# A change to a kernel

A Trainium2 kernel in raw Bass. Each change is traced through the code before it is run; then its result is given, and at the end why.

## The inputs

From the reference program:

~~~python
D_MODEL = 1024
BATCH = 1
SEQ = 1024
DEPTH = 1
N_META = 16
MIX_WIDTH = D_MODEL
ATTN_WIDTH = MIX_WIDTH // 2
POOL_WIDTH = MIX_WIDTH - ATTN_WIDTH
ATTN_HEAD_DIM = 64
ATTN_HEADS = ATTN_WIDTH // (2 * ATTN_HEAD_DIM)
ATTN_VALUE_DIM = 2 * ATTN_HEAD_DIM
POOL_WINDOWS = (2, 4, 8, 16)
POOL_GROUPS = len(POOL_WINDOWS)
POOL_GROUP_DIM = POOL_WIDTH // POOL_GROUPS
IN_WIDTH = 3 * ATTN_WIDTH + POOL_WIDTH
N_EXPERTS = 16
EXPERT_CAPACITY_FACTOR = 2
D_FF = 2048
ROPE_THETA = 10000.0
Q_BLOCK = 128
EPS = 1e-6
kernel_name = "hymba_diffattn_pool_ecmoe_block"
_drawn_inputs = setup_inputs
def setup_inputs(seed: int = 0) -> dict:
    key = jax.random.key(seed)
    ks = jax.random.split(key, 20)
    f32 = jnp.float32
    nrm = lambda k, shape, s: jax.random.normal(k, shape, f32) * s
    gain = lambda k, shape: 1.0 + 0.01 * jax.random.normal(k, shape, f32)
    return {
        "x": nrm(ks[0], (BATCH, SEQ, D_MODEL), 1.0),
        "meta_tokens": nrm(ks[1], (N_META, D_MODEL), 1.0),
        "ln1_g": gain(ks[2], (DEPTH, D_MODEL)),
        "w_in": nrm(ks[3], (DEPTH, D_MODEL, IN_WIDTH), D_MODEL ** -0.5),
        "q_norm_g": gain(ks[4], (DEPTH, ATTN_HEAD_DIM)),
        "k_norm_g": gain(ks[5], (DEPTH, ATTN_HEAD_DIM)),
        "lambda_q1": nrm(ks[6], (DEPTH, ATTN_HEAD_DIM), 0.1),
        "lambda_k1": nrm(ks[7], (DEPTH, ATTN_HEAD_DIM), 0.1),
        "lambda_q2": nrm(ks[8], (DEPTH, ATTN_HEAD_DIM), 0.1),
        "lambda_k2": nrm(ks[9], (DEPTH, ATTN_HEAD_DIM), 0.1),
        "subln_g": gain(ks[10], (DEPTH, ATTN_VALUE_DIM)),
        "pool_w": nrm(ks[11], (DEPTH, POOL_GROUPS, POOL_GROUP_DIM, POOL_GROUP_DIM), POOL_GROUP_DIM ** -0.5),
        "pool_scale": gain(ks[12], (DEPTH, POOL_WIDTH)),
        "w_out": nrm(ks[13], (DEPTH, MIX_WIDTH, D_MODEL), MIX_WIDTH ** -0.5),
        "ln2_g": gain(ks[14], (DEPTH, D_MODEL)),
        "w_router": nrm(ks[15], (DEPTH, D_MODEL, N_EXPERTS), D_MODEL ** -0.5),
        "w_gate": nrm(ks[16], (DEPTH, N_EXPERTS, D_MODEL, D_FF), D_MODEL ** -0.5),
        "w_up": nrm(ks[17], (DEPTH, N_EXPERTS, D_MODEL, D_FF), D_MODEL ** -0.5),
        "w_down": nrm(ks[18], (DEPTH, N_EXPERTS, D_FF, D_MODEL), D_FF ** -0.5),
    }
def setup_inputs(seed=0):
    import zlib
    import numpy as np
    out = dict(_drawn_inputs(seed))
    spreads = {}
    factors = {'ln1_g': 4.781,
     'q_norm_g': 8.0,
     'k_norm_g': 7.616,
     'lambda_q1': 11.607,
     'lambda_k2': 22.328,
     'subln_g': 64.0,
     'pool_scale': 21.987,
     'ln2_g': 18.195}
    for name, (base, spread) in spreads.items():
        noise = np.random.default_rng([zlib.crc32(name.encode()), seed]).standard_normal(out[name].shape)
        drawn = base * np.exp(spread * noise) if base else spread * noise
        out[name] = __import__('jax').numpy.asarray(drawn.astype(out[name].dtype))
    for name, factor in factors.items():
        out[name] = (out[name] * factor).astype(out[name].dtype)
    return out
~~~

## The kernel

This version passes the check below. Parts that the changes do not touch are left out, as marked.

~~~python
from contextlib import ExitStack
import numpy as np
import concourse.bass as bass
from concourse import mybir
F32 = mybir.dt.float32
F32R = mybir.dt.float32r
BF16 = mybir.dt.bfloat16
U32 = mybir.dt.uint32
I32 = mybir.dt.int32
ACT = mybir.ActivationFunctionType
ALU = mybir.AluOpType
AX = mybir.AxisListType
P = 128
D = 1024
SEQ = 1024
META = 16
L = SEQ + META
KD = D // P
NT = -(-L // P)
HEADS = 4
DH = 64
DV = 2 * DH
GROUPS = 4
# ... lines 24 to 26 left out
CAP = 2 * L // E
# ... lines 28 to 31 left out
ROWS = [min(P, L - P * t) for t in range(NT)]
CHUNK3 = [(3 * P * c, sum(ROWS[3 * c:3 * c + 3])) for c in range(NT // 3)]
OFF = (0, 348, 694)
WID = (348, 346, 346)
CHS, CHW = 346, 348
LS = 3 * CHW
KEY0 = [OFF[c] + P * j for c in range(3) for j in range(3)]
KEYS = [(P, P, WID[c] - 2 * P)[j] for c in range(3) for j in range(3)]
KPOS = [CHW * c + OFF[c] - CHS * c + P * j for c in range(3) for j in range(3)]
PADW = 8
LP = L + 2 * PADW
ROUNDS = -(-CAP // 8)
SLOT = 8 * 512
FT = FF // P
RAW, CUT = 4, 3
CG, CD = FF // 256, D // 256
CH = CG + CD
TILES = 2 * CH
SMALL = 204160
# ... lines 51 to 56 stand in the diff
C_SIN = C_COS + L
C_END = C_SIN + L
def constants():
    c = np.zeros((P, C_END), np.float32)
    p = np.arange(P)
    c[p, C_ID + p] = 1.0
    c[:, C_BLK:C_BLK + P] = (p[:, None] // DH == p[None, :] // DH) / DH
    c[:, C_ONE:C_ONE + P] = 1.0 / DV
    t = np.arange(L)
    for g, w in enumerate(WINDOWS):
        count = np.minimum(t + w // 2, L) - np.maximum(t - w // 2, 0)
# ... lines 68 to 73 left out
    c[:, C_COS:C_COS + L] = np.cos(ang)
    c[:, C_SIN:C_SIN + L] = np.sin(ang) * np.where(p % DH < half, -1.0, 1.0)[:, None]
    return c
def block_kernel(nc, x, meta_tokens, ln1_g, w_in, q_norm_g, k_norm_g, lambda_q1, lambda_k1,
                 lambda_q2, lambda_k2, subln_g, pool_w, pool_scale, w_out, ln2_g, w_router,
                 w_gate, w_up, w_down, consts, out):
    sums = nc.dram_tensor("sums", [L, D], F32, kind="Internal").ap()
    table = nc.dram_tensor("table", [L, D], F32, kind="Internal").ap()
    parts = nc.dram_tensor("parts", [2 * HEADS, 2, P, L], F32, kind="Internal").ap()
    ctx = ExitStack()
    with ctx:
        def sem(name):
            return ctx.enter_context(nc.semaphore(name))
# ... lines 87 to 93 stand in the diff
        v_lo = at("v_lo", 151680, [NT, HEADS * DV], F32R)
# ... lines 95 to 101 stand in the diff
        aT_hi = at("aT_hi", 170112, [NT, 3 * P], F32R)
        aT_lo = at("aT_lo", 183936, [NT, 3 * P], F32R)
        w_out_r = [at(f"w_out_r{i}", off, [SLOT]) for i, off in ((0, 24960), (1, 66304))]
        out_r = at("out_r", 133248, [9 * D])
        out_half = at("out_half", 201984, [512])
# ... lines 107 to 121 stand in the diff
        rt = [tmp_r[:, i * CHW:(i + 1) * CHW] for i in (5, 6)]
        ta = [tmp_r[:, 7 * CHW:8 * CHW], at("ta1", 200576, [CHW])[:, :]]
        tb = tmp_r[:, 8 * CHW:9 * CHW]
        whole = at("whole", 201984, [CHW])
# ... lines 126 to 132 stand in the diff
        hn = [cut(out_r, (4 + i) * D, D) for i in (0, 1)]
        hnT = [cut(out_r, (6 + i) * D, D, a=KD) for i in (0, 1)]
        g2 = out_r[:, 8 * D:9 * D]
        affT = trig_r[0:E, D:D + L]
        lgT = tmp_r[0:E, 0:NT * P]
        lg = cut(tmp_r, NT * P, NT * E, a=NT)
        mv, mif, mi = (tmp_r[0:E, at:at + 8 * ROUNDS] for at in (1500, 1700, 1900))
        mi = mi.bitcast(U32)
        raw = [at(f"raw{i}", i * 4 * SLOT, [SLOT]) for i in range(RAW)]
        w_hi = [at(f"w_hi{i}", (RAW + i) * 4 * SLOT, [SLOT], F32R) for i in range(CUT)]
        w_lo = [at(f"w_lo{i}", (RAW + CUT) * 4 * SLOT + i * 2 * SLOT, [SLOT], BF16) for i in range(CUT)]
        place = [(RAW + CUT) * 4 * SLOT + CUT * 2 * SLOT]
# ... lines 145 to 157 left out
        yT = next_at("yT", [KD, CAP])
        xg_r, xgx_r, y_r, yx_r = (next_at(n, [D]) for n in ("xg", "xgx", "y", "yx"))
# ... lines 160 to 162 left out
        def sb(name, shape, dt=F32):
            here = nc_rest[0]
            nc_rest[0] += -(-int(np.prod(shape[1:])) * 4 // 32) * 32
            return nc.alloc_sbuf_tensor_at(name, shape, dt, offset=base + here)
        cst = sb("cst", [P, C_COS])
        ident = cst[:, C_ID:C_ID + P]
        blk_mean = cst[:, C_BLK:C_BLK + P]
        dv_mean = cst[:, C_ONE:C_ONE + P]
# ... lines 171 to 177 stand in the diff
        lamv = sb("lamv", [P, 4, DH])
        lamj = sb("lamj", [P, DH])
        lam = sb("lam", [P, 5])
        eps = sb("eps", [P, 1])
        st = sb("st", [P, 4, NT])
        st2 = sb("st2", [P, 4, NT])
        mx = sb("mx", [P, 2, 2])
        nb = sb("nb", [P, 2, 2])
        zs = sb("zs", [P, 2, 4, 2])
        rl = sb("rl", [P, 2])
        sm = sb("sm", [P, 3, NT])
        idx = sb("idx", [P, 2, E], I32)
        gat = sb("gat", [P, 2, E])
        gidx = sb("gidx", [P, 2], I32)
        sidx = sb("sidx", [P, 2], I32)
        gcur = sb("gcur", [P, 2])
        PS = ctx.enter_context(nc.psum_tensor("PS", [P, 8, 512], F32))
        def two_banks(b, rows=P):
# ... lines 196 to 202 stand in the diff
        s_stk = [sem("s_stk0"), sem("s_stk1")]
        v_lo_ready = sem("v_lo_ready")
        eps_set, pad_set = sem("eps_set"), sem("pad_set")
        ssq, var_ready, std_ready, xs_ready, xtr, hT_ready = (
            sem(n) for n in ("ssq", "var_ready", "std_ready", "xs_ready", "xtr", "hT_ready"))
        proj_done, proj_taken, ms_done, sw_done, rt_ready, qk_ready, sq_ready = (
            sem(n) for n in ("proj_done", "proj_taken", "ms_done", "sw_done", "rt_ready", "qk_ready",
                             "sq_ready"))
        dve_chain, pool_chain, pads_set, win_ready, pool_d = (
            sem(n) for n in ("dve_chain", "pool_chain", "pads_set", "win_ready", "pool_d"))
        lam_dot, lam_exp, lam_ready = sem("lam_dot"), sem("lam_exp"), sem("lam_ready")
        scores, nb_ready, exp_done, diff_ready, tr_done, tr_hi, tr_lo = (
            sem(n) for n in ("scores", "nb_ready", "exp_done", "diff_ready", "tr_done", "tr_hi", "tr_lo"))
        cos_ready, hi_staged = sem("cos_ready"), sem("hi_staged")
        rl_ready, map1_ready = sem("rl_ready"), sem("map1_ready")
        pv_third, pool_done, pool_taken, half_done, b7_taken = (
            sem(n) for n in ("pv_third", "pool_done", "pool_taken", "half_done", "b7_taken"))
        osq, oms, ort, o_ready = sem("osq"), sem("oms"), sem("ort"), sem("o_ready")
        s_half, h_ready = sem("s_half"), sem("h_ready")
        s_hx, s_hp = [sem("s_hx0"), sem("s_hx1")], [sem("s_hp0"), sem("s_hp1")]
        wo_done, h2_ready, ssq2, var2, std2, hn_ready, hn_tr, hnT_ready, rout_done, lgT_ready = (
            sem(n) for n in ("wo_done", "h2_ready", "ssq2", "var2", "std2", "hn_ready", "hn_tr",
                             "hnT_ready", "rout_done", "lgT_ready"))
        s_sums, s_table = [sem("s_sums0"), sem("s_sums1")], [sem("s_table0"), sem("s_table1")]
        lg_tr, lg_sub, lg_exp, aff_ready, aff_tr, ids_ready, ids_tr, route_ready = (
            sem(n) for n in ("lg_tr", "lg_sub", "lg_exp", "aff_ready", "aff_tr", "ids_ready",
                             "ids_tr", "route_ready"))
        s_w = [[sem(f"s_w{i}{h}") for h in (0, 1)] for i in range(RAW)]
        gidx_set, s_gath, s_gathx, xg_tr, xh_ready, xl_ready = (
            sem(n) for n in ("gidx_set", "s_gath", "s_gathx", "xg_tr", "xh_ready", "xl_ready"))
        hi_ready, lo_ready, tile_done, part_ready, gu_ready, silu_ready, ahi_ready = (
            sem(n) for n in ("hi_ready", "lo_ready", "tile_done", "part_ready", "gu_ready", "silu_ready",
                             "ahi_ready"))
        a_pool, a_mul, a_dve, ypart_ready, y_ready, y_tr, y_taken, gcur_set = (
            sem(n) for n in ("a_pool", "a_mul", "a_dve", "ypart_ready", "y_ready", "y_tr", "y_taken", "gcur_set"))
        sidx_set, s_scat, s_scatx, s_out = (sem(n) for n in ("sidx_set", "s_scat", "s_scatx", "s_out"))
# ... lines 239 to 241 left out
        half_turns = {s: n for n, s in enumerate([s for s in range(3, TURNS) if s % 3 < 2][:2 * NT])}
# ... lines 243 to 250 left out
        LATE = 7
        def o_bank(j):
            return j % 6 if j < LATE else 7
        block = ctx.enter_context(nc.Block())
        @block.sync
# ... lines 256 to 261 stand in the diff
                else:
# ... lines 263 to 295 stand in the diff
            for n in range(2 * NT):
                t, half = n // 2, n % 2
                sp.wait_ge(b7_taken, b7_use["half", n] + 1)
                sp.dma_start(sums[P * t:P * t + ROWS[t], 512 * half:512 * half + 512], out_half[0:ROWS[t], :]
                             ).then_inc(s_half, 16)
            def load(e, c):
                one, s = bass.ds(e, 1), c % RAW
                for h in range(2):
                    if c < CG:
                        w = (w_gate, w_up)[h][0].rearrange("e (k p) f -> e p k f", p=P)
                        src = w[one, :, :, 256 * c:256 * c + 256]
                    else:
                        w = w_down[0].rearrange("e (k p) n -> e p k n", p=P)
                        src = w[one, :, 8 * h:8 * h + 8, 256 * (c - CG):256 * (c - CG) + 256]
                    sp.dma_start(raw[s][:, 2048 * h:2048 * h + 2048].rearrange("p (k n) -> p k n", k=8),
                                 src.rearrange("e p k n -> p (e k) n")).then_inc(s_w[s][h], 16)
# ... lines 312 to 320 left out
            sp.dma_start(g2, ln2_g[0, :].partition_broadcast(P)).then_inc(s_g2, 16)
            def load_hx(t):
# ... lines 323 to 328 left out
                else:
                    a = P * t - META
                    sp.dma_start(hx[b][0:ROWS[t], :], x[0, a:a + ROWS[t], :]).then_inc(s_hx[b], 16)
            def load_hp(t):
                if t >= 2:
                    sp.wait_ge(h_ready, t - 1)
                sp.dma_start(hp_r[t % 2][0:ROWS[t], :], sums[P * t:P * t + ROWS[t], :]).then_inc(s_hp[t % 2], 16)
# ... lines 336 to 356 left out
            sp.dma_start(out[0], sums[META:L, :]).then_inc(s_out, 16)
            sp.wait_ge(s_out, 16)
        @block.gpsimd
        def _(pool):
            steps = [0]
            def link(ins):
                steps[0] += 1
# ... lines 364 to 370 stand in the diff
            pool.wait_ge(pads_set, 2 * GROUPS)
            def windows(g):
                pool.wait_ge(proj_taken, G0 + 3 * (g + 1))
                src = pbuf[:, g, :]
                for lv in range(g + 1):
                    reach = 2 ** g - 2 ** lv if lv else 2 ** g - 1
                    lo, hi = PADW - reach, PADW + L + reach
# ... lines 378 to 380 left out
                    dst = lev[(g * (g + 1) // 2 + lv) % 2]
                    ins = pool.tensor_tensor(dst[:, lo:hi], src[:, lo - a:hi - a], src[:, lo + b:hi + b], ALU.add)
                    if lv < g:
                        link(ins)
                    src = dst
# ... lines 386 to 392 stand in the diff
                        pool.dma_start(stk[h % 2][at, m, 0:2, :],
                                     parts[2 * h, :, DH * m:DH * m + DH, :].rearrange("a p t -> p a t")).then_inc(s_stk[h % 2], 16)
                    pool.dma_start(stk[h % 2][at, :, 2, :],
                                 parts[2 * h + 1, half].rearrange("(m p) t -> p m t", m=2)).then_inc(s_stk[h % 2], 16)
            def cosines(i):
                W, at = WID[i % 3], slice(OFF[i % 3], OFF[i % 3] + WID[i % 3])
                pool.wait_ge(proj_taken, Q0 + i + 1)
                if i >= 2:
                    pool.wait_ge(qk_ready, i - 1)
                pool.tensor_tensor(ta[i % 2][:, 0:W], qg[i % 3][:, 0:W], cosT[:, at], ALU.mult).then_inc(cos_ready, 1)
            windows(0)
            pool.wait_ge(s_trig, 16)
            cosines(0)
            for i in range(6 * HEADS):
                W = WID[i % 3]
                if i + 1 < 6 * HEADS:
                    cosines(i + 1)
                pool.wait_ge(hi_staged, i + 1)
                if i:
                    pool.wait_ge(qk_ready, i)
                link(pool.tensor_tensor(whole[:, 0:W], ta[i % 2][:, 0:W], rt[i % 2][:, 0:W], ALU.mult))
                pool.tensor_tensor(stage[i % 2][:, 1, 0:W], whole[:, 0:W], stage[i % 2][:, 0, 0:W].bitcast(F32),
# ... lines 415 to 423 stand in the diff
            pool.wait_ge(scores, 4 * NT)
            load_heads(3)
            def gather(e):
                pool.tensor_copy(gidx[:, 0:1], idx[:, 0, bass.ds(e, 1)]).then_inc(gidx_set, 1)
                pool.tensor_copy(gidx[0:CAPX, 1:2], idx[0:CAPX, 1, bass.ds(e, 1)]).then_inc(gidx_set, 1)
# ... lines 429 to 455 left out
            def hidden(e, c, first=False):
# ... lines 457 to 460 left out
                pool.tensor_tensor(act_f[c % 2][:], silu[c % 2][:], up, ALU.mult).then_inc(a_pool, 1)
                pool.tensor_tensor(a_bf[:, 2 * c:2 * c + 2, :], silu[c % 2][:], up, ALU.mult).then_inc(a_pool, 1)
                pool.wait_ge(ahi_ready, CG * e + c + 1)
                pool.tensor_tensor(a_hl[:, 2 * c:2 * c + 2, CAP:2 * CAP], act_f[c % 2][:],
                                   a_hl[:, 2 * c:2 * c + 2, 0:CAP].bitcast(F32), ALU.subtract).then_inc(a_pool, 1)
# ... lines 466 to 485 left out
            pool.wait_ge(s_scatx, 16 * E)
        @block.scalar
        def _(act):
            act.wait_ge(eps_set, 1)
            def root1(t):
# ... lines 491 to 521 stand in the diff
                act.activation(sq[i % 2][:, 0:W], PS[:, bank, 0:W], ACT.Square).then_inc(sq_ready, 1)
# ... lines 523 to 529 stand in the diff
                if i >= 2:
                    act.wait_ge(qk_ready, i - 1)
                act.wait_ge(proj_taken, Q0 + i + 1)
                half = DH // 2
                for b in range(P // half):
                    src, dst = slice(half * b, half * b + half), slice(half * (b ^ 1), half * (b ^ 1) + half)
                    act.activation(qs_r[i % 2][dst, 0:W], qg[i % 3][src, 0:W], ACT.Copy).then_inc(sw_done, 1)
# ... lines 537 to 539 left out
            def exps(s, m):
                R = ROWS[s % NT]
# ... lines 542 to 555 left out
            def take_hi(s, b):
# ... lines 557 to 560 left out
                act.activation(aT_hi[:, 3 * b:3 * b + 3, col:col + R],
                               PS[:, 6, 0:3 * P].rearrange("p (n r) -> p n r", n=3)[:, :, 0:R], ACT.Copy).then_inc(tr_hi, 1)
            def take_pv(j):
# ... lines 564 to 566 left out
                act.activation(mixT[:, h, at:at + N], PS[:, 7, 0:N], ACT.Copy).then_inc(b7_taken, 1)
            def take_pool(n):
                g, c = n // 3, n % 3
                act.wait_ge(pool_done, n + 1)
                act.activation(mixT[:, HEADS + g, OFF[c]:OFF[c] + WID[c]], PS[:, n % 4, 0:WID[c]], ACT.Identity,
                               scale=psc[:, g:g + 1]).then_inc(pool_taken, 1)
            def take_half(n):
# ... lines 574 to 577 left out
                act.activation(out_half[0:R, :], PS[0:R, 7, :], ACT.Copy).then_inc(b7_taken, 1)
            for n in range(3 * GROUPS):
                take_pool(n)
            def square_o(j):
                at, W = CHUNK3[j // HEADS]
                if j >= 2:
                    act.wait_ge(oms, j - 1)
                act.activation(o_sq[j % 2][:, 0:W], mixT[:, j % HEADS, at:at + W], ACT.Square).then_inc(osq, 1)
            def root_o(j):
                W = CHUNK3[j // HEADS][1]
# ... lines 588 to 590 left out
                act.activation(o_rt[j % 2][:, 0:W], PS[:, o_bank(j), 0:W], ACT.Sqrt, bias=eps[:, 0:1]).then_inc(ort, 1)
            for i in (0, 1):
                act.wait_ge(s_stage[i], 16 * 3 * HEADS)
            for s in range(TURNS):
# ... lines 595 to 613 left out
                for j in early_subln.get(s, ()):
                    if j == 0:
                        act.wait_ge(b7_taken, b7_use["pv", 3 * (HEADS - 1)] + 1)
# ... lines 617 to 622 left out
            def take_hn(t):
# ... lines 624 to 627 left out
                act.activation(hnT[t % 2][:, :, 0:R], two_banks(4).rearrange("p (k r) -> p k r", k=KD)[:, :, 0:R],
                               ACT.Copy).then_inc(hnT_ready, 1)
            def take_logits(t):
                R = ROWS[t]
                act.wait_ge(rout_done, t + 1)
                act.activation(lgT[:, P * t:P * t + R], PS[0:E, 6, 0:R], ACT.Copy).then_inc(lgT_ready, 1)
            for t in range(NT):
# ... lines 635 to 645 left out
                act.activation(hn[b][0:R, :], h2[b][0:R, :], ACT.Square, accum_out=st2[0:R, 0, t:t + 1]).then_inc(ssq2, 1)
# ... lines 647 to 654 left out
            def cut_hi(e, c, h, first=False):
# ... lines 656 to 658 left out
                act.activation(w_hi[c % CUT][:, 2048 * h:2048 * h + 2048], raw[c % RAW][:, 2048 * h:2048 * h + 2048],
                               ACT.Copy).then_inc(hi_ready, 1)
# ... lines 661 to 673 left out
            def hidden_hi(e, c):
# ... lines 675 to 678 left out
                act.activation(a_hl[:, 2 * c:2 * c + 2, 0:CAP], act_f[c % 2][:], ACT.Copy).then_inc(ahi_ready, 1)
            def take_ypart(e, t):
                act.wait_ge(tile_done, TILES * e + 2 * CG + t + 1)
                act.activation(ypart[t % 2][:], PS[:, 4 + t % 2, CAP:2 * CAP], ACT.Copy).then_inc(ypart_ready, 1)
# ... lines 683 to 688 left out
            def take_y(e, rest, first=False):
                act.wait_ge(y_tr, 2 * e + rest + 1)
                act.wait_ge(gcur_set, 2 * e + 2)
                if not rest:
# ... lines 693 to 695 left out
                    act.activation(y_sb, two_banks(6), ACT.Identity, scale=gcur[:, 0:1]).then_inc(y_taken, 1)
                else:
                    act.activation(yx_sb, two_banks(6, CAPX), ACT.Identity, scale=gcur[0:CAPX, 1:2]).then_inc(y_taken, 1)
# ... lines 699 to 736 left out
        def _(dve):
# ... lines 738 to 740 left out
                ins.then_inc(dve_chain, 1)
                return steps[0]
            def link(ins):
                dve.wait_ge(dve_chain, count(ins))
            def scale_rows(t):
# ... lines 746 to 760 stand in the diff
                    dve.wait_ge(ssq, t + 1)
                    dve.tensor_scalar(st[0:R, 1, t:t + 1], st[0:R, 0, t:t + 1], 1.0 / D, EPS, ALU.mult, ALU.add
# ... lines 763 to 777 stand in the diff
                                               ALU.mult, ALU.add, lam[:, m:m + 1])
                ins.then_inc(lam_dot, 1)
                dve.wait_ge(lam_dot, m + 1)
            dve.tensor_scalar(sg[:, 1:2], sg[:, 0:1], 1.0 - LAM_INIT, None, ALU.mult)
            def pool_diff(g):
# ... lines 783 to 785 left out
                for a, b in ((PADW, 0), (PADW + L - 8, 8)):
                    link(dve.tensor_tensor(s[:, a:a + 8], s[:, a:a + 8], edge[:, g, b:b + 8], ALU.mult))
                dve.scalar_tensor_tensor(out=pbuf[:, g, PADW:PADW + L], in0=s[:, PADW:PADW + L], scalar=1.0 / w,
                                         in1=pbuf[:, g, PADW:PADW + L], op0=ALU.mult, op1=ALU.subtract
                                         ).then_inc(pool_d, 1)
            dve.wait_ge(s_trig, 16)
# ... lines 792 to 797 stand in the diff
                    dve.wait_ge(hi_staged, i)
                link(dve.tensor_tensor(tb[:, 0:W], qs_r[i % 2][:, 0:W], sinT[:, at], ALU.mult))
                dve.wait_ge(rt_ready, i + 1)
                count(dve.tensor_tensor(ta[i % 2][:, 0:W], ta[i % 2][:, 0:W], tb[:, 0:W], ALU.add))
                link(dve.reciprocal(rt[i % 2][:, 0:W], rt[i % 2][:, 0:W]))
                if i >= 2:
                    dve.wait_ge(s_stage[i % 2], 16 * (i // 2))
                dve.tensor_tensor(stage[i % 2][:, 0, 0:W], ta[i % 2][:, 0:W], rt[i % 2][:, 0:W], ALU.mult
                                  ).then_inc(hi_staged, 1)
                if i % 5 == 4 and i // 5 < GROUPS:
                    pool_diff(i // 5)
            dve.wait_ge(lam_exp, 1)
            link(dve.tensor_tensor(lam[:, 4:5], lam[:, 2:3], lam[:, 3:4], ALU.subtract))
            link(dve.tensor_scalar(lam[:, 4:5], lam[:, 4:5], LAM_INIT, None, ALU.add))
            def row_max(s, m):
                R = ROWS[s % NT]
                dve.wait_ge(scores, 2 * s + m + 1)
                return count(dve.tensor_reduce(mx[0:R, s % 2, m:m + 1], PS[0:R, 3 * m:3 * m + 3, 0:CHW], AX.XY, ALU.max))
            def exp_bias(s, m, max_done):
                R, b = ROWS[s % NT], s % 2
                dve.wait_ge(dve_chain, max_done)
                dve.tensor_scalar(nb[0:R, b, m:m + 1], mx[0:R, b, m:m + 1], -SCALE, None, ALU.mult).then_inc(nb_ready, 1)
# ... lines 820 to 831 left out
            def map1_factor(s, recip_done):
                R, b = ROWS[s % NT], s % 2
                dve.wait_ge(dve_chain, recip_done)
                dve.tensor_tensor(rl[0:R, b:b + 1], zs[0:R, b, 3, 1:2], lam[0:R, 4:5], ALU.mult).then_inc(rl_ready, 1)
            def difference(s):
                R, b = ROWS[s % NT], s % 2
                dve.wait_ge(map1_ready, s + 1)
                dve.scalar_tensor_tensor(out=probs_a[s % 3][0:R, :], in0=probs_a[s % 3][0:R, :],
                                         scalar=zs[0:R, b, 3, 0:1], in1=probs_b[b][0:R, :],
                                         op0=ALU.mult, op1=ALU.subtract).then_inc(diff_ready, 1)
            def take_lo(s, b):
                R, col = ROWS[s % NT], (s % 3) * P
                dve.wait_ge(tr_hi, 3 * s + b + 1)
                dve.tensor_tensor(aT_lo[:, 3 * b:3 * b + 3, col:col + R],
                                  PS[:, 6, 0:3 * P].rearrange("p (n r) -> p n r", n=3)[:, :, 0:R],
                                  aT_hi[:, 3 * b:3 * b + 3, col:col + R].bitcast(F32), ALU.subtract).then_inc(tr_lo, 1)
            def scale_o(j):
                at, W = CHUNK3[j // HEADS]
# ... lines 850 to 852 left out
                dve.scalar_tensor_tensor(out=o, in0=o, scalar=sg[:, 1:2], in1=o_rt[j % 2][:, 0:W],
                                         op0=ALU.mult, op1=ALU.mult).then_inc(o_ready, 1)
# ... lines 855 to 880 left out
            dve.memset(lgT[:, L:NT * P], 0.0).then_inc(pad_set, 1)
            dve.wait_ge(s_g2, 16)
            for t in range(NT):
# ... lines 884 to 890 left out
                dve.tensor_tensor(h2[b][0:R, :], two_banks(2 * b, R), hx[b][0:R, :], ALU.add).then_inc(h2_ready, 1)
# ... lines 892 to 896 left out
                dve.scalar_tensor_tensor(out=hn[b][0:R, :], in0=h2[b][0:R, :], scalar=st2[0:R, 3, t:t + 1],
                                         in1=g2[0:R, :], op0=ALU.mult, op1=ALU.mult).then_inc(hn_ready, 1)
# ... lines 899 to 901 left out
            dve.tensor_tensor(lg, lp, sm[:, 0, :].unsqueeze(2).broadcast_to([P, NT, E]), ALU.subtract).then_inc(lg_sub, 1)
# ... lines 903 to 905 left out
            dve.tensor_tensor(lg, lg, sm[:, 2, :].unsqueeze(2).broadcast_to([P, NT, E]), ALU.mult).then_inc(aff_ready, 1)
# ... lines 907 to 919 left out
            def cut_lo(e, c, h):
                cols = slice(2048 * h, 2048 * h + 2048)
                dve.wait_ge(hi_ready, TILES * e + 2 * c + h + 1)
                dve.tensor_tensor(w_lo[c % CUT][:, cols], raw[c % RAW][:, cols], w_hi[c % CUT][:, cols].bitcast(F32),
                                  ALU.subtract).then_inc(lo_ready, 1)
# ... lines 925 to 935 left out
            def last_hidden(e):
# ... lines 937 to 940 left out
                dve.tensor_tensor(act_f[c % 2][:], silu[c % 2][:], up, ALU.mult).then_inc(a_mul, 1)
                dve.tensor_tensor(a_bf[:, 2 * c:2 * c + 2, :], silu[c % 2][:], up, ALU.mult)
                dve.wait_ge(ahi_ready, CG * e + c + 1)
                dve.tensor_tensor(a_hl[:, 2 * c:2 * c + 2, CAP:2 * CAP], act_f[c % 2][:],
                                  a_hl[:, 2 * c:2 * c + 2, 0:CAP].bitcast(F32), ALU.subtract).then_inc(a_dve, 1)
            def sum_y(e, t, first=False):
                if t == 0 and not first:
                    dve.wait_ge(y_tr, 2 * e)
                dve.wait_ge(ypart_ready, KD * e + t + 1)
                dve.tensor_tensor(yT[:, t, :], PS[:, 4 + t % 2, 0:CAP], ypart[t % 2][:], ALU.add).then_inc(y_ready, 1)
            def take_x(e, b):
                n = min(3, KD - 3 * b)
                ks = slice(3 * b, 3 * b + n)
                src = PS[:, 6 + b % 2, 0:n * CAP].rearrange("p (k c) -> p k c", k=n)
# ... lines 955 to 957 left out
                dve.tensor_copy(x_bf[:, ks, :], src).then_inc(xl_ready, 1)
# ... lines 959 to 993 left out
        def _(pe):
            pe.wait_ge(s_cst, 16)
            for t in range(NT):
                R = ROWS[t]
                pe.wait_ge(xs_ready, t + 1)
                if t >= 2:
                    pe.wait_ge(hT_ready, 2 * (t - 1))
                for k in range(KD):
                    ins = pe.transpose(PS[:, 2 * (t % 2) + k // 4, (k % 4) * P:(k % 4) * P + R],
                                       xt(t)[0:R, k * P:(k + 1) * P], ident[0:R, 0:R])
                ins.then_inc(xtr, 1)
            def stats(i):
                W = WID[i % 3]
                pe.wait_ge(sq_ready, i + 1)
                if i >= 2:
                    pe.wait_ge(rt_ready, i - 1)
                pe.matmul(PS[:, 4 + i % 2, 0:W], blk_mean, sq[i % 2][:, 0:W], start=True, stop=True).then_inc(ms_done, 1)
            def bank_free(i):
                if i >= 4:
                    pe.wait_ge(proj_taken, i - 3)
# ... lines 1014 to 1045 stand in the diff
            def score(s, m):
                h, q = s // NT, s % NT
                R, b = ROWS[q], (s // NT) % 2
                if q == 0 and m == 0:
                    pe.wait_ge(s_stk[b], 16 * 6 * (h // 2 + 1))
                if s:
# ... lines 1052 to 1057 left out
            def transposes(s, b):
                R = ROWS[s % NT]
# ... lines 1060 to 1100 left out
            def mean_o(j):
                W = CHUNK3[j // HEADS][1]
# ... lines 1103 to 1105 left out
                pe.matmul(PS[:, o_bank(j), 0:W], dv_mean, o_sq[j % 2][:, 0:W], start=True, stop=True).then_inc(oms, 1)
            pe.wait_ge(s_small, 32)
            pe.wait_ge(proj_taken, ITEMS)
            for n in range(3 * GROUPS):
                pool_product(n)
            pe.wait_ge(qk_ready, 6 * HEADS)
            pe.wait_ge(pool_taken, 3 * GROUPS)
# ... lines 1113 to 1158 left out
            for t in range(NT):
                R = ROWS[t]
                pe.wait_ge(o_ready, HEADS * (t // 3 + 1))
# ... lines 1162 to 1206 left out
            def gate_up(e, n, early=False):
# ... lines 1208 to 1214 left out
                for h in range(2):
                    bank = 2 * f + h
                    hi, lo = (w[c % CUT][:, 2048 * h:2048 * h + 2048].rearrange("p (k n) -> p k n", k=KD)
# ... lines 1218 to 1225 left out
            def down(e, t, ks, early=False):
                c, f0 = CG + t // 2, (t % 2) * P
                if ks[0] == 0:
# ... lines 1229 to 1232 left out
                    if not early:
                        pe.wait_ge(y_ready, KD * e + t - 1)
                elif t == 0:
                    pe.wait_ge(a_dve, e + 1)
                hi, lo = (w[c % CUT][:, :].rearrange("p (k n) -> p k n", k=FT) for w in (w_hi, w_lo))
# ... lines 1238 to 1245 left out
            def y_transposes(e, rest, last=False):
                if rest:
                    pe.wait_ge(y_taken, 2 * e + 1)
                else:
                    pe.wait_ge(y_ready, KD * e + KD)
                    if not last:
                        pe.wait_ge(xl_ready, 6 * e + 12)
                for d in range(KD):
                    src = yT[:, d, P:CAP] if rest else yT[:, d, 0:P]
# ... lines 1255 to 1297 left out
~~~

## The check

Each version is built for the chip and then run in the instruction-level simulator with its race detector on. The run must end, and the outputs must be finite and agree with the reference within bounds. A version can fail by a data race, a semaphore race, a deadlock, NaN or inf, wrong values, a read of memory that it has not written, or a refusal by the build. The simulator fills memory that was never written with NaN and refuses most reads of bytes that still belong to an earlier tile.

## Change 1, to the kernel above

~~~diff
--- before.py
+++ after.py
@@ -51,6 +51,12 @@
 G0 = NT
 Q0 = G0 + 3 * GROUPS
 ITEMS = Q0 + 6 * HEADS
+BLOCKS = (ITEMS - G0) // 3
+W_COL = [3 * HEADS * DV + P * g for g in range(GROUPS)] + [HEADS * DV + P * h for h in range(HEADS)] + [
+    P * h for h in range(HEADS)]
+def qk_part(i):
+    is_k = i < 3 * HEADS
+    return 2 * ((i // 3) % HEADS) + is_k, int(is_k)
 C_ID, C_BLK, C_ONE = 0, P, 2 * P
 C_EDGE = 3 * P
 C_COS = C_EDGE + GROUPS * 16
@@ -87,7 +93,17 @@
         base = -(-nc.sbuf_base // 64) * 64
         def at(name, offset, shape, dt=F32):
             return nc.alloc_sbuf_tensor_at(name, [P] + shape, dt, offset=base + offset)
-        ring = at("ring", 0, [4 * SLOT + 2 * 192])
+        w_raw = [at(f"w_raw{i}", i * 4 * D, [KD, P]) for i in (0, 1)]
+        w_in_hi = [at(f"w_in_hi{i}", 8192 + i * 8192, [KD, P], F32R) for i in range(4)]
+        w_in_lo = [at(f"w_in_lo{i}", 12288 + i * 8192, [KD, P], F32R) for i in range(4)]
+        w_v_hi = at("w_v_hi", 8192, [KD, HEADS * DV], F32R)
+        w_v_lo = at("w_v_lo", 24576, [KD, HEADS * DV], F32R)
+        w_v = at("w_v", 170112, [KD, HEADS * DV])
+        hT_hi = at("hT_hi", 99968, [KD, L], F32R)
+        hT_lo6 = at("hT_lo6", 40960, [6, L], F32R)
+        hT_lo2 = at("hT_lo2", 91648, [2, L], F32R)
+        x_r = at("x_r", 133248, [NT * D])
+        g1 = at("g1", 66304, [D])
         px_r = at("px_r", 66304, [8 * D + 224])
         mix_r = at("mix_r", 99968, [KD * L])
         v_hi = at("v_hi", 133248, [NT, HEADS * DV], F32R)
@@ -95,7 +111,6 @@
         trig_r = at("trig_r", 170112, [2 * L])
         tmp_r = at("tmp_r", 178432, [9 * CHW])
         stage = [at(f"stage{i}", 190976 + i * 2784, [2, CHW], F32R) for i in (0, 1)]
-        x_last = at("x_last", 197760, [D])
         stk = [at(f"stk{i}", off, [2, 3, L], F32R) for i, off in ((0, 41344), (1, 0))]
         probs_a = [at(f"probs_a{i}", 83200 + i * 4192, [LS]) for i in range(3)]
         probs_b = [at(f"probs_b{i}", off, [LS]) for i, off in ((0, 83200 + 3 * 4192), (1, 197760))]
@@ -107,15 +122,13 @@
         hp_r = [at(f"hp_r{i}", off, [D]) for i, off in ((0, 197760), (1, 170112))]
         o_sq = [at(f"o_sq{i}", 41344 + 1536 * i, [3 * P]) for i in (0, 1)]
         o_rt = [at(f"o_rt{i}", 44416 + 1536 * i, [3 * P]) for i in (0, 1)]
-        def slot(s):
-            return ring[:, s * SLOT:(s + 1) * SLOT]
         def cut(region, at, n, **how):
             part = region[:, at:at + n]
             return part.rearrange("p (a b) -> p a b", **how) if how else part
         def xt(t):
-            return px_r[:, t * D:(t + 1) * D] if t < NT - 1 else x_last[:, :]
-        hT = mix_r[:, :].rearrange("p (k t) -> p k t", k=KD)
-        w_in_sb = [slot(s).rearrange("p (k n) -> p k n", k=KD) for s in range(4)]
+            return x_r[:, t * D:(t + 1) * D]
+        def hT_lo(k):
+            return hT_lo6[:, k, :] if k < 6 else hT_lo2[:, k - 6, :]
         cosT, sinT = trig_r[:, 0:L], trig_r[:, L:2 * L]
         sq = [tmp_r[:, i * CHW:(i + 1) * CHW] for i in (0, 1)]
         qg = [tmp_r[:, i * CHW:(i + 1) * CHW] for i in (2, 3, 4)]
@@ -126,7 +139,7 @@
         qs_r = [at(f"qs{i}", off, [CHW]) for i, off in ((0, 197760), (1, 199168))]
         pbuf = cut(px_r, 0, GROUPS * LP, a=GROUPS)
         lev = [px_r[:, (GROUPS + i) * LP:(GROUPS + i + 1) * LP] for i in (0, 1)]
-        mixT = hT
+        mixT = mix_r[:, :].rearrange("p (k t) -> p k t", k=KD)
         w_out_sb = [w[:, :].rearrange("p (k n) -> p k n", k=KD) for w in w_out_r]
         hx = [cut(out_r, i * D, D) for i in (0, 1)]
         h2 = [cut(out_r, (2 + i) * D, D) for i in (0, 1)]
@@ -171,7 +184,6 @@
         edge = cst[:, C_EDGE:C_COS].rearrange("p (g c) -> p g c", g=GROUPS)
         poolw = sb("poolw", [P, GROUPS, P])
         wr = sb("wr", [P, KD, E])
-        g1 = sb("g1", [P, KD])
         gq = sb("gq", [P, 2])
         sg = sb("sg", [P, 2])
         psc = sb("psc", [P, GROUPS])
@@ -196,7 +208,9 @@
             return PS[0:rows, b:b + 2, :].rearrange("p b n -> p (b n)")
         s_cst, s_trig, s_par, s_lam, s_g2 = (sem(n) for n in ("s_cst", "s_trig", "s_par", "s_lam", "s_g2"))
         s_x = [sem(f"s_x{t}") for t in range(NT)]
-        s_win = [sem(f"s_win{j}") for j in range(4)]
+        s_g1, s_wv, s_win = sem("s_g1"), sem("s_wv"), [sem("s_win0"), sem("s_win1")]
+        wv_hi, wv_lo, win_hi, win_lo, hT_hi_ready = (
+            sem(n) for n in ("wv_hi", "wv_lo", "win_hi", "win_lo", "hT_hi_ready"))
         s_small = sem("s_small")
         s_wout = [sem("s_wout0"), sem("s_wout1")]
         s_stage = [sem("s_stage0"), sem("s_stage1")]
@@ -256,6 +270,8 @@
         def _(sp):
             sp.dma_start(cst[:], consts[:, 0:C_COS]).then_inc(s_cst, 16)
             for t in range(NT):
+                if t == 1:
+                    sp.dma_start(g1[:], ln1_g[0, :].partition_broadcast(P)).then_inc(s_g1, 16)
                 if t == 0:
                     sp.dma_start(xt(0)[0:META, :], meta_tokens).then_inc(s_x[0], 16)
                     sp.dma_start(xt(0)[META:P, :], x[0, 0:P - META, :]).then_inc(s_x[0], 16)
@@ -263,33 +279,42 @@
                     a = P * t - META
                     sp.dma_start(xt(t)[0:ROWS[t], :], x[0, a:a + ROWS[t], :]).then_inc(s_x[t], 16)
             with nc.allow_non_contiguous_dma(reason="small parameters"):
-                sp.dma_start(g1[:], ln1_g.rearrange("o (k p) -> p (o k)", p=P)).then_inc(s_par, 16)
                 for m in range(2):
                     at = slice(DH * m, DH * m + DH)
                     sp.dma_start(gq[at, 0:1], q_norm_g.rearrange("o p -> p o")).then_inc(s_par, 16)
                     sp.dma_start(gq[at, 1:2], k_norm_g.rearrange("o p -> p o")).then_inc(s_par, 16)
                 sp.dma_start(sg[:, 0:1], subln_g.rearrange("o p -> p o")).then_inc(s_par, 16)
                 sp.dma_start(psc[:], pool_scale.rearrange("o (g p) -> p (o g)", p=P)).then_inc(s_par, 16)
-            for j in (2, 3, 0, 1):
-                sp.dma_start(w_in_sb[j], w_in[0].rearrange("(k p) n -> p k n", p=P)[:, :, 512 * j:512 * j + 512]
-                             ).then_inc(s_win[j], 16)
-                if j == 2:
-                    sp.dma_start(trig_r[:], consts[:, C_COS:C_END]).then_inc(s_trig, 16)
-                if j == 3:
-                    with nc.allow_non_contiguous_dma(reason="small parameters"):
-                        for n, v in enumerate((lambda_q1, lambda_k1, lambda_q2, lambda_k2)):
-                            sp.dma_start(lamv[:, n, :], v[0, :].partition_broadcast(P)).then_inc(s_lam, 16)
-                        sp.dma_start(poolw[:], pool_w[0].rearrange("g c d -> c g d")).then_inc(s_small, 16)
-                        sp.dma_start(wr[:], w_router[0].rearrange("(k p) e -> p k e", p=P)).then_inc(s_small, 16)
+            w_cols = w_in[0].rearrange("(k p) n -> p k n", p=P)
+            sp.dma_start(w_v[:], w_cols[:, :, 2 * HEADS * DV:3 * HEADS * DV]).then_inc(s_wv, 16)
+            def load_block(b):
+                sp.dma_start(w_raw[b % 2][:], w_cols[:, :, W_COL[b]:W_COL[b] + P]).then_inc(s_win[b % 2], 16)
+            load_block(0)
+            load_block(1)
+            with nc.allow_non_contiguous_dma(reason="small parameters"):
+                for n, v in enumerate((lambda_q1, lambda_k1, lambda_q2, lambda_k2)):
+                    sp.dma_start(lamv[:, n, :], v[0, :].partition_broadcast(P)).then_inc(s_lam, 16)
+                sp.dma_start(poolw[:], pool_w[0].rearrange("g c d -> c g d")).then_inc(s_small, 16)
+                sp.dma_start(wr[:], w_router[0].rearrange("(k p) e -> p k e", p=P)).then_inc(s_small, 16)
+            sp.wait_ge(wv_lo, 4)
+            sp.dma_start(trig_r[:], consts[:, C_COS:C_END]).then_inc(s_trig, 16)
             def load_w_out(half):
                 sp.dma_start(w_out_sb[half], w_out[0].rearrange("(k p) n -> p k n", p=P)[:, :, 512 * half:512 * half + 512]
                              ).then_inc(s_wout[half], 16)
+            for b in range(2, GROUPS + 2):
+                sp.wait_ge(win_lo, b - 1)
+                load_block(b)
             for i in range(6 * HEADS):
-                n, c = i // 3, i % 3
+                n, c = qk_part(i)[0], i % 3
+                b = GROUPS + 2 + i // 3
+                if i % 3 == 0 and b < BLOCKS:
+                    sp.wait_ge(win_lo, b - 1)
+                    load_block(b)
                 sp.wait_ge(qk_ready, i + 1)
                 sp.dma_start(parts[n, :, :, OFF[c]:OFF[c] + WID[c]].rearrange("a p t -> p a t"),
                              stage[i % 2][:, :, 0:WID[c]].bitcast(F32)).then_inc(s_stage[i % 2], 16)
             sp.wait_ge(proj_done, ITEMS)
+            sp.wait_ge(s_stk[0], 16 * 6)
             load_w_out(0)
             sp.wait_ge(pool_done, 3 * GROUPS)
             load_w_out(1)
@@ -364,7 +389,7 @@
                 ins.then_inc(pool_chain, 1)
                 pool.wait_ge(pool_chain, steps[0])
             pool.memset(eps[:], EPS).then_inc(eps_set, 1)
-            pool.wait_ge(xtr, NT)
+            pool.wait_ge(xs_ready, NT)
             for g in range(GROUPS):
                 pool.memset(pbuf[:, g, 0:PADW], 0.0).then_inc(pads_set, 1)
                 pool.memset(pbuf[:, g, PADW + L:LP], 0.0).then_inc(pads_set, 1)
@@ -386,7 +411,7 @@
                 ins.then_inc(win_ready, 1)
             def load_heads(h):
                 for i in (0, 1):
-                    pool.wait_ge(s_stage[i], 16 * 3 * (h + 1))
+                    pool.wait_ge(s_stage[i], 16 * ((3 * HEADS + 3 * (h + 1) + 1 - i) // 2))
                 for half in range(2):
                     at = slice(DH * half, DH * half + DH)
                     for m in range(2):
@@ -415,9 +440,8 @@
                                    ALU.subtract).then_inc(qk_ready, 1)
                 if i % 5 == 4 and i // 5 + 1 < GROUPS:
                     windows(i // 5 + 1)
-                if i == 9:
-                    load_heads(0)
             pool.wait_ge(proj_done, ITEMS)
+            load_heads(0)
             load_heads(1)
             pool.wait_ge(scores, 2 * NT)
             load_heads(2)
@@ -491,31 +515,53 @@
                 R = ROWS[t]
                 act.wait_ge(var_ready, t + 1)
                 act.activation(st[0:R, 2, t:t + 1], st[0:R, 1, t:t + 1], ACT.Sqrt).then_inc(std_ready, 1)
-            for t in range(NT):
+            def take_hT_hi(t):
                 R = ROWS[t]
-                act.wait_ge(s_x[t], 32 if t == 0 else 16)
-                act.activation(two_banks(4 + 2 * (t % 2), R), xt(t)[0:R, :], ACT.Square,
-                               accum_out=st[0:R, 0, t:t + 1]).then_inc(ssq, 1)
-                if t:
+                act.wait_ge(xtr, t + 1)
+                act.activation(hT_hi[:, :, P * t:P * t + R],
+                               two_banks(2 * (t % 2)).rearrange("p (k r) -> p k r", k=KD)[:, :, 0:R], ACT.Copy
+                               ).then_inc(hT_hi_ready, 1)
+            for t in range(NT + 2):
+                if t < NT:
+                    R = ROWS[t]
+                    act.wait_ge(s_x[t], 32 if t == 0 else 16)
+                    act.activation(two_banks(4 + 2 * (t % 2), R), xt(t)[0:R, :], ACT.Square,
+                                   accum_out=st[0:R, 0, t:t + 1]).then_inc(ssq, 1)
+                if 1 <= t <= NT:
                     root1(t - 1)
-            root1(NT - 1)
+                if t >= 2:
+                    take_hT_hi(t - 2)
+                n = t - (NT - 2)
+                if n >= 0:
+                    act.wait_ge(s_wv, 16)
+                    act.activation(w_v_hi[:, 2 * n:2 * n + 2, :], w_v[:, 2 * n:2 * n + 2, :], ACT.Copy).then_inc(wv_hi, 1)
+            def cut_block_hi(b):
+                act.wait_ge(s_win[b % 2], 16 * (b // 2 + 1))
+                act.wait_ge(proj_done, NT if b < 4 else G0 + 3 * (b - 4) + 3)
+                act.activation(w_in_hi[b % 4][:], w_raw[b % 2][:], ACT.Copy).then_inc(win_hi, 1)
             def rope_root(i):
                 act.wait_ge(ms_done, i + 1)
                 if i >= 2:
                     act.wait_ge(qk_ready, i - 1)
                 W = WID[i % 3]
                 act.activation(rt[i % 2][:, 0:W], PS[:, 4 + i % 2, 0:W], ACT.Sqrt, bias=eps[:, 0:1]).then_inc(rt_ready, 1)
-            act.wait_ge(s_par, 16 * 7)
+            act.wait_ge(s_par, 16 * 6)
             for t in range(NT):
                 act.wait_ge(proj_done, t + 1)
                 act.activation(v_hi[0:KEYS[t], t, :], PS[0:KEYS[t], t % 4, :], ACT.Copy).then_inc(proj_taken, 1)
+            cut_block_hi(0)
+            cut_block_hi(1)
             for n in range(3 * GROUPS):
                 i, g, c = G0 + n, n // 3, n % 3
+                if n % 3 == 0:
+                    cut_block_hi(n // 3 + 2)
                 act.wait_ge(proj_done, i + 1)
                 act.activation(pbuf[:, g, PADW + OFF[c]:PADW + OFF[c] + WID[c]], PS[:, i % 4, 0:WID[c]], ACT.Copy
                                ).then_inc(proj_taken, 1)
             for i in range(6 * HEADS):
-                n, W, bank = i // 3, WID[i % 3], (Q0 + i) % 4
+                W, bank, b = WID[i % 3], (Q0 + i) % 4, GROUPS + i // 3
+                if i % 3 == 0 and b + 2 < BLOCKS:
+                    cut_block_hi(b + 2)
                 act.wait_ge(proj_done, Q0 + i + 1)
                 if i >= 2:
                     act.wait_ge(ms_done, i - 1)
@@ -523,7 +569,7 @@
                 if i >= 3:
                     act.wait_ge(qk_ready, i - 2)
                     act.wait_ge(sw_done, 4 * (i - 2))
-                act.activation(qg[i % 3][:, 0:W], PS[:, bank, 0:W], ACT.Identity, scale=gq[:, n % 2:n % 2 + 1]
+                act.activation(qg[i % 3][:, 0:W], PS[:, bank, 0:W], ACT.Identity, scale=gq[:, qk_part(i)[1]:qk_part(i)[1] + 1]
                                ).then_inc(proj_taken, 1)
                 if i:
                     rope_root(i - 1)
@@ -746,15 +792,17 @@
                 R = ROWS[t]
                 dve.wait_ge(std_ready, t + 1)
                 link(dve.reciprocal(st[0:R, 3, t:t + 1], st[0:R, 2, t:t + 1]))
-                dve.tensor_scalar(xt(t)[0:R, :], xt(t)[0:R, :], st[0:R, 3, t:t + 1], None, ALU.mult).then_inc(xs_ready, 1)
-            def take_xt(t):
+                dve.scalar_tensor_tensor(out=xt(t)[0:R, :], in0=xt(t)[0:R, :], scalar=st[0:R, 3, t:t + 1],
+                                         in1=g1[0:R, :], op0=ALU.mult, op1=ALU.mult).then_inc(xs_ready, 1)
+            def take_hT_lo(t):
                 R = ROWS[t]
-                dve.wait_ge(xtr, t + 1)
-                for b in range(2):
-                    gain = g1[:, 4 * b:4 * b + 4].unsqueeze(2).broadcast_to([P, 4, R])
-                    dve.tensor_tensor(hT[:, 4 * b:4 * b + 4, P * t:P * t + R],
-                                      PS[:, 2 * (t % 2) + b, :].rearrange("p (k r) -> p k r", k=4)[:, :, 0:R],
-                                      gain, ALU.mult).then_inc(hT_ready, 1)
+                cols = slice(P * t, P * t + R)
+                src = two_banks(2 * (t % 2)).rearrange("p (k r) -> p k r", k=KD)[:, :, 0:R]
+                dve.wait_ge(hT_hi_ready, t + 1)
+                dve.tensor_tensor(hT_lo6[:, :, cols], src[:, 0:6, :], hT_hi[:, 0:6, cols].bitcast(F32), ALU.subtract
+                                  ).then_inc(hT_ready, 1)
+                dve.tensor_tensor(hT_lo2[:, :, cols], src[:, 6:8, :], hT_hi[:, 6:8, cols].bitcast(F32), ALU.subtract
+                                  ).then_inc(hT_ready, 1)
             for t in range(NT + 2):
                 if t < NT:
                     R = ROWS[t]
@@ -763,15 +811,27 @@
                                       ).then_inc(var_ready, 1)
                 if 1 <= t <= NT:
                     scale_rows(t - 1)
-                if t == 2:
-                    dve.wait_ge(s_par, 16 * 7)
+                if t == 0:
+                    dve.wait_ge(s_g1, 16)
                 if t >= 2:
-                    take_xt(t - 2)
+                    take_hT_lo(t - 2)
+                n = t - (NT - 2)
+                if n >= 0:
+                    dve.wait_ge(wv_hi, n + 1)
+                    dve.tensor_tensor(w_v_lo[:, 2 * n:2 * n + 2, :], w_v[:, 2 * n:2 * n + 2, :],
+                                      w_v_hi[:, 2 * n:2 * n + 2, :].bitcast(F32), ALU.subtract).then_inc(wv_lo, 1)
+            def cut_block_lo(b):
+                dve.wait_ge(win_hi, b + 1)
+                dve.tensor_tensor(w_in_lo[b % 4][:], w_raw[b % 2][:], w_in_hi[b % 4][:].bitcast(F32), ALU.subtract
+                                  ).then_inc(win_lo, 1)
             for t in range(NT):
                 R = KEYS[t]
                 dve.wait_ge(proj_taken, t + 1)
                 dve.tensor_tensor(v_lo[0:R, t, :], PS[0:R, t % 4, :], v_hi[0:R, t, :].bitcast(F32), ALU.subtract
                                   ).then_inc(v_lo_ready, 1)
+            for b in range(GROUPS + 2):
+                cut_block_lo(b)
+            dve.wait_ge(s_par, 16 * 6)
             dve.wait_ge(s_lam, 64)
             for m in range(2):
                 ins = dve.tensor_tensor_reduce(lamj[:], lamv[:, 2 * m, :], lamv[:, 2 * m + 1, :], 1.0, 0.0,
@@ -792,6 +852,8 @@
             for i in range(6 * HEADS):
                 W = WID[i % 3]
                 at = slice(OFF[i % 3], OFF[i % 3] + W)
+                if i % 3 == 0 and GROUPS + i // 3 + 2 < BLOCKS:
+                    cut_block_lo(GROUPS + i // 3 + 2)
                 dve.wait_ge(sw_done, 4 * i + 4)
                 dve.wait_ge(cos_ready, i + 1)
                 if i:
@@ -1014,32 +1076,35 @@
                     if i - 4 < NT:
                         pe.wait_ge(v_lo_ready, i - 3)
             pe.wait_ge(hT_ready, 2 * NT)
-            pe.wait_ge(s_win[2], 16)
+            pe.wait_ge(wv_lo, 4)
             for t in range(NT):
                 R = KEYS[t]
+                toks = slice(KEY0[t], KEY0[t] + R)
                 bank_free(t)
                 for k in range(KD):
-                    ins = pe.matmul(PS[0:R, t % 4, :], hT[:, k, KEY0[t]:KEY0[t] + R], w_in_sb[2][:, k, :],
-                                    start=k == 0, stop=k == KD - 1)
+                    for n, (h, w) in enumerate(((hT_hi[:, k, toks], w_v_hi), (hT_hi[:, k, toks], w_v_lo),
+                                                (hT_lo(k)[:, toks], w_v_hi))):
+                        ins = pe.matmul(PS[0:R, t % 4, :], h, w[:, k, :], start=k == 0 and n == 0,
+                                        stop=k == KD - 1 and n == 2)
                 ins.then_inc(proj_done, 1)
-            pe.wait_ge(s_win[3], 16)
-            pe.wait_ge(pads_set, 2 * GROUPS)
-            for n in range(3 * GROUPS):
-                i, g, c = G0 + n, n // 3, n % 3
+            def block_item(i):
+                b, c = (i - G0) // 3, (i - G0) % 3
+                toks = slice(OFF[c], OFF[c] + WID[c])
+                if c == 0:
+                    pe.wait_ge(win_lo, b + 1)
                 bank_free(i)
                 for k in range(KD):
-                    ins = pe.matmul(PS[:, i % 4, 0:WID[c]], w_in_sb[3][:, k, P * g:P * g + P],
-                                    hT[:, k, OFF[c]:OFF[c] + WID[c]], start=k == 0, stop=k == KD - 1)
+                    hi, lo = w_in_hi[b % 4][:, k, :], w_in_lo[b % 4][:, k, :]
+                    for n, (w, h) in enumerate(((hi, hT_hi[:, k, toks]), (hi, hT_lo(k)[:, toks]),
+                                                (lo, hT_hi[:, k, toks]))):
+                        ins = pe.matmul(PS[:, i % 4, 0:WID[c]], w, h, start=k == 0 and n == 0,
+                                        stop=k == KD - 1 and n == 2)
                 ins.then_inc(proj_done, 1)
+            pe.wait_ge(pads_set, 2 * GROUPS)
+            for i in range(G0, Q0):
+                block_item(i)
             for i in range(6 * HEADS):
-                n, c = i // 3, i % 3
-                if i in (0, 3):
-                    pe.wait_ge(s_win[n % 2], 16)
-                bank_free(Q0 + i)
-                for k in range(KD):
-                    ins = pe.matmul(PS[:, (Q0 + i) % 4, 0:WID[c]], w_in_sb[n % 2][:, k, P * (n // 2):P * (n // 2) + P],
-                                    hT[:, k, OFF[c]:OFF[c] + WID[c]], start=k == 0, stop=k == KD - 1)
-                ins.then_inc(proj_done, 1)
+                block_item(Q0 + i)
                 if i:
                     stats(i - 1)
             stats(6 * HEADS - 1)
~~~

### Trace

1. Hunks in order.
 - Constants: BLOCKS, W_COL, qk_part.
 - SBUF map: ring, hT and x_last go. w_raw x2, w_in_hi/lo x4, w_v_hi/lo, w_v, hT_hi, hT_lo6/lo2, x_r and a broadcast g1 arrive.
 - Semaphores: s_win[4] becomes s_win[2]; s_g1, s_wv, wv_hi/lo, win_hi/lo, hT_hi_ready are new.
 - SP: g1 load, s_par 7 to 6, per-block weight loads inside the staging loop, an s_stk[0] wait.
 - Pool: pads wait on xs_ready; load_heads(0) moves after the loop with a new s_stage count.
 - ACT and DVE: hi/lo cuts of hT, w_v and blocks.
 - PE: three products per projection.

2. Map, in bytes. w_raw fills 0..8192. Four hi/lo pairs fill 8192..40960, the same bytes as w_v_hi (8192..24576) and w_v_lo (24576..40960). hT_lo6 is 40960..65920. g1 is 66304..70400. hT_lo2 is 91648..99968, and the second lev ends at 66304 + 6*1056*4 = 91648, so they meet without overlap. hT_hi is 99968..133248, x_r 133248..170112, and w_v 170112..186496 lies over trig_r and part of tmp_r. Nothing reaches the small region at 204160.

3. Are shared bytes released before reuse? Pads overlay g1, whose last read is the DVE op incrementing xs_ready; `pool.wait_ge(xs_ready, NT)` covers it. trig_r goes over w_v after `sp.wait_ge(wv_lo, 4)`, and each wv_lo increment follows the ACT read through wv_hi. v_hi overlays x_r only after proj_done, which follows hT_ready 18 and so every transpose. stk0 lies over hT_lo6, and load_heads(0) now follows `pool.wait_ge(proj_done, ITEMS)`. w_out half 0 at 24960..41344 has the same wait. All are ordered.

4. Column order and counts. BLOCKS = (45 - 9)/3 = 12: blocks 0-3 are pool columns from 1536, 4-7 K from 512, 8-11 Q from 0. qk_part(0) = (1, 1) puts K of head 0 in parts[1] with gain column 1; qk_part(12) = (0, 0) is Q. load_heads(0) needs items 0..14: stage 0 holds 8, (12+3+1)//2 = 8; stage 1 holds 7, 15//2 = 7. s_par has 4 + 1 + 1 = 6 DMAs. The numbers agree.

5. Front loop. ACT at t=2 squares tile 2, takes root 1, then takes hT_hi(0) on xtr 1. That needs xs_ready 1, which DVE supplies at t=1 from std_ready 1, from ACT t=1. DVE take_hT_lo(0) follows hT_hi_ready 1. PE transposes of t=2 into banks 0,1 wait hT_ready 2, both lo subtractions. The last trip t=10 takes tile 8 (R=16) and w_v slice n=3, making wv_lo 4. No cycle here. Fp32 Squares write banks 4-7, apart from the transposes. ACT and DVE write the split operands in SBUF, legal for both.

6. Slot reuse in w_in_hi/lo. Blocks 0-3 wait proj_done 9, all V products. Block 4 waits 9 + 0 + 3 = 12, the end of block 0. DVE's lo write follows win_hi. w_raw: load b waits win_lo b-1, so block b-2 is fully cut, hi before lo. Because of that wait two loads never share one s_win count.

7. Does the block pipeline run through the pool phase? SP loads 0, 1, then 2 (win_lo 1) to 5 (win_lo 4). ACT cuts 0, 1, then 2, 3, 4, 5 at n = 0, 3, 6, 9. Block 5 waits proj_done 9+3+3 = 15, already passed. DVE runs cut_block_lo 0..5 in one row without other waits. PE block 2 needs win_lo 3. This phase progresses.

8. Question: does the Q/K phase keep the same lead between load and cut? SP: `b = GROUPS + 2 + i // 3`, so i=0 loads block 6 after win_lo 5, before any qk_ready wait. ACT i=0 cuts block 6: s_win[0] >= 16*4, met by blocks 0, 2, 4, 6. That trip works.

9. Next, block 7. SP must first finish trips 0, 1 and 2, whose waits are `sp.wait_ge(qk_ready, i + 1)`: trip 2 waits qk_ready 3. Only at trip 3 does it reach load_block(7). ACT at i=3 runs `cut_block_hi(b + 2)` with b = 4 + 1 = 5, also block 7, as its first act. It waits s_win[1] >= 16*(7//2 + 1) = 64. Loads of blocks 1, 3 and 5 gave 48. So ACT at the start of i=3 stands until qk_ready is 3.

10. Can qk_ready reach 3 without ACT's i=3 body? Item 2's increment is Pool's subtraction, after `pool.wait_ge(hi_staged, i + 1)` = 3. DVE's third hi_staged follows `dve.wait_ge(rt_ready, i + 1)` = 3. The third rt_ready is rope_root(2), and ACT issues it under `if i: rope_root(i - 1)`, at i=3, after the qg activation and therefore after cut_block_hi(7). At i=2 ACT issued only rope_root(1). ACT's instruction stream is in order (the Trainium skill describes ScalarE as strict FIFO), so rope_root(2) cannot pass the blocked cut.

11. The cycle: ACT cut_block_hi(7) waits for the block 7 DMA; SP waits for qk_ready 3 before issuing it; Pool waits for hi_staged 3; DVE waits for rt_ready 3; ACT owes rt_ready 3 behind the cut. No other printed line increments rt_ready or loads block 7. SP's queue is in order for its waits, and the DMA is not issued before them. The other conditions (win_lo 6, proj_done 9+9+3 = 21) are met and do not help.

12. Remaining places. The s_stk[0] wait for 96 matches six DMAs of load_heads(0), but it is past the stop, as are the moved head loads. PE's bank_free and the PSUM grouping, start on k=0, n=0 and stop on k=7, n=2, are sound.

13. Ranking: no earlier fault in memory, shapes or counts was found in the printed lines. The cycle of steps 9-11 is certain on every schedule and comes at the fourth Q/K item. The forecast is that the kernel hangs there.

Verdict before the run: it deadlocks (chance of passing: 4 in 100).

### Result

The version deadlocked.

~~~text
DeadlockException: Deadlock detected!
simulate(): machine quiescent with 7 timeline(s) still parked — deadlock:
  Core 0: ACT waits for SP, SP waits for PL, PL waits for ACT.
  The program has branches, so an instruction said to be still to come may never run.
  Core 0: ACT is stuck at I-1264 (EventSemaphore, just before kernel.py:541): s_win1 (Sem117) is 48 and must be >= 64. SP I-198 (DMACopy, kernel.py:291) would add 16, but comes 1 instruction after I-196, where SP is stuck; 2 more instructions would add to it.
  Core 0: SP is stuck at I-196 (DMACopy, kernel.py:314): qk_ready (Sem144) is 2 and must be >= 3. PL I-555 (TensorTensor, kernel.py:439) would add 1, but comes 4 instructions after I-549, where PL is stuck; 21 more instructions would add to it.
  Core 0: PL is stuck at I-549 (EventSemaphore, just before kernel.py:427): proj_taken (Sem140) is 24 and must be >= 25. ACT I-1271 (Activation, kernel.py:572) would add 1, but comes 5 instructions after I-1264, where ACT is stuck; 20 more instructions would add to it.
  Core 0: DVE is stuck at I-3371 (TensorTensor, kernel.py:863): rt_ready (Sem143) is 2 and must be >= 3. ACT I-1274 (Activation, kernel.py:547) would add 1, but comes 7 instructions after I-1264, where ACT is stuck; 21 more instructions would add to it.
  Core 0: PE is stuck at I-6203 (EventSemaphore, just before kernel.py:1072): sq_ready (Sem145) is 3 and must be >= 4. ACT I-1268 (Activation, kernel.py:568) would add 1, but comes 3 instructions after I-1264, where ACT is stuck; 20 more instructions would add to it.
~~~

## Trying a fix

Steps 9 to 11 found this cycle: ACT's `s_win1` 48 of 64, SP's `qk_ready` 2 of 3, DVE's `rt_ready` 2 of 3. Pool stops earlier than step 10 said, in `cosines(3)`: `proj_taken` 24 of 25. Loading each block one block sooner cures both.

~~~diff
--- before.py
+++ after.py
@@ -302,10 +302,10 @@
                 sp.dma_start(w_out_sb[half], w_out[0].rearrange("(k p) n -> p k n", p=P)[:, :, 512 * half:512 * half + 512]
                              ).then_inc(s_wout[half], 16)
-            for b in range(2, GROUPS + 2):
+            for b in range(2, GROUPS + 3):
                 sp.wait_ge(win_lo, b - 1)
                 load_block(b)
             for i in range(6 * HEADS):
                 n, c = qk_part(i)[0], i % 3
-                b = GROUPS + 2 + i // 3
+                b = GROUPS + 3 + i // 3
                 if i % 3 == 0 and b < BLOCKS:
                     sp.wait_ge(win_lo, b - 1)
~~~

SP now loads block 6 before the loop, block 7 at item 0 and block 11 at item 12. ACT's cut at item 3j then needs a load issued at SP's item 3j-3, after `qk_ready` 3j-3, which needs no later ACT work. The `win_lo` count b-1 still frees each `w_raw` half, and at item 3j the 6+j it asks for comes from DVE's item 3j-3. Wrong values or races in the attention phase, hidden so far, remain the risk. Chance of passing: 88 in 100.

The patched version passed the check.

The run bears out both edits together: the kernel ends with right values and no race, though it was not run on a chip. The patch cures the fault and gives up no part of the change. In "Steps 9 to 11 found this cycle", DVE's wait is a side branch: the message's cycle is ACT, SP, Pool. It is step 11, not step 10, that places Pool at `hi_staged`; step 10 only names that wait as one before the third `qk_ready`. For j = 0 the forecast's source is DVE's row of six cuts.

## Why change 1 failed

The code gives the rule: SP's stream is in order, so a load placed after `sp.wait_ge(qk_ready, i + 1)` cannot be issued before that wait is met. Before the change all w_in loads were issued ahead of the staging loop, so none stood behind qk_ready.

The same waits would hang a chip (not run); the Trainium skill's page on hangs lists unsatisfiable semaphore waits as a usual cause.

The trace in hindsight. The forecast was right, and steps 9 and 10 decided it: block 7 is loaded in SP's trip 3 but needed at the start of ACT's i=3.

Step 11 is false in one link: "Pool waits for hi_staged 3". At i=2 Pool first calls `cosines(i + 1)`, so it never reaches that wait. The third qk_ready is held back directly by ACT's missing qg activation. The hi_staged chain of step 10 is real in the code, and would have held Pool at its next unmet wait.

The patched version passed, so the moved head loads, whose order and counts steps 3 and 4 found right, and PE's remaining products, whose grouping step 12 judged sound, have now run too.

To carry over. When bulk loads are moved into a loop that also waits on results, check for each load that no wait in front of it depends on work that comes after the consumer's wait for that load; compare the trip that issues it with the trip that needs it.
